# A change to a kernel

A Trainium2 kernel in Tile for eight cores. Each change is traced through the code before it is run; then its result is given, and at the end why.

## The inputs

From the reference program:

~~~python
D_MODEL = 2048
BATCH = 1
SEQ = 256
DEPTH = 1
N_META = 16
HEAD_DIM = 128
Q_BLOCK = 128
ROPE_THETA = 10000.0
EPS = 1e-6
NEG = -1e30
A_HEADS = 8
A_WIDTH = A_HEADS * HEAD_DIM
A_KV_RANK = 512
IDX_HEADS = 16
IDX_DIM = 64
TOPK_MAX = 256
B_HEADS = 8
B_WIDTH = B_HEADS * HEAD_DIM
N_GROUPS = 4
EXPERTS_PER_GROUP = 4
N_EXPERTS = N_GROUPS * EXPERTS_PER_GROUP
TOP_K_IN_GROUP = 2
D_FF_EXPERT = 512
IN_SPLITS = (A_WIDTH, A_KV_RANK, IDX_HEADS * IDX_DIM, IDX_DIM, IDX_HEADS,
             B_WIDTH, B_WIDTH, B_WIDTH, B_HEADS, D_MODEL, D_MODEL)
IN_WIDTH = (A_WIDTH + A_KV_RANK + IDX_HEADS * IDX_DIM + IDX_DIM + IDX_HEADS
            + 3 * B_WIDTH + B_HEADS + 2 * D_MODEL)
kernel_name = 'hybrid_dsa_fox_hier_moe'
_drawn_inputs = setup_float32
def setup_float32(seed: int = 0) -> dict:
    key = jax.random.key(0)
    ks = jax.random.split(key, 24)
    f32 = jnp.float32
    def nrm(k, shape, scale):
        return jax.random.normal(k, shape, f32) * scale
    def gain(k, shape):
        return 1.0 + 0.05 * jax.random.normal(k, shape, f32)
    return {
        'x': nrm(ks[0], (BATCH, SEQ, D_MODEL), 1.0),
        'meta_tokens': nrm(ks[1], (N_META, D_MODEL), 1.0),
        'g_mix': gain(ks[2], (DEPTH, D_MODEL)),
        'w_in': nrm(ks[3], (DEPTH, D_MODEL, IN_WIDTH), D_MODEL ** -0.5),
        'g_kv': gain(ks[4], (DEPTH, A_KV_RANK)),
        'w_kv_up': nrm(ks[5], (DEPTH, A_KV_RANK, 2 * A_WIDTH), A_KV_RANK ** -0.5),
        'g_idx_k': gain(ks[6], (DEPTH, IDX_DIM)),
        'b_f': 3.0 + nrm(ks[7], (DEPTH, B_HEADS), 0.5),
        'w_branch_a': nrm(ks[8], (DEPTH, A_WIDTH, D_MODEL), A_WIDTH ** -0.5),
        'w_branch_b': nrm(ks[9], (DEPTH, B_WIDTH, D_MODEL), B_WIDTH ** -0.5),
        'w_out': nrm(ks[10], (DEPTH, D_MODEL, D_MODEL), D_MODEL ** -0.5),
        'g_ffn': gain(ks[11], (DEPTH, D_MODEL)),
        'w_group': nrm(ks[12], (DEPTH, D_MODEL, N_GROUPS), D_MODEL ** -0.5),
        'b_group': nrm(ks[13], (DEPTH, N_GROUPS), 0.01),
        'w_expert': nrm(ks[14], (DEPTH, D_MODEL, N_EXPERTS), D_MODEL ** -0.5),
        'b_expert': nrm(ks[15], (DEPTH, N_EXPERTS), 0.01),
        'w_gate_e': nrm(ks[16], (DEPTH, N_EXPERTS, D_MODEL, D_FF_EXPERT), D_MODEL ** -0.5),
        'w_up_e': nrm(ks[17], (DEPTH, N_EXPERTS, D_MODEL, D_FF_EXPERT), D_MODEL ** -0.5),
        'w_down_e': nrm(ks[18], (DEPTH, N_EXPERTS, D_FF_EXPERT, D_MODEL), D_FF_EXPERT ** -0.5),
        'g_final': gain(ks[19], (D_MODEL,)),
    }
def setup_float32(seed=0):
    import zlib
    import numpy as np
    out = dict(_drawn_inputs(seed))
    spreads = {}
    factors = {'b_group': 3.516, 'b_expert': 17.9}
    for name, (base, spread) in spreads.items():
        noise = np.random.default_rng([zlib.crc32(name.encode()), seed]).standard_normal(out[name].shape)
        drawn = base * np.exp(spread * noise) if base else spread * noise
        out[name] = __import__('jax').numpy.asarray(drawn.astype(out[name].dtype))
    for name, factor in factors.items():
        out[name] = (out[name] * factor).astype(out[name].dtype)
    return out
def setup_inputs():
    return {k: jnp.asarray(v).astype(jnp.bfloat16) for k, v in setup_float32(0).items()}
~~~

## The kernel

This version passes the check below.

~~~python
import numpy as np
import ml_dtypes
import concourse.bass as bass
from concourse import mybir
BF = mybir.dt.bfloat16
F32 = mybir.dt.float32
ALU = mybir.AluOpType
ACT = mybir.ActivationFunctionType
AX = mybir.AxisListType
GROUPS = [list(range(8))]
EPS = 1e-6
NEG = -1e30
SH = ("core_a", "core_b", "hbm")
T = 272
NB = 512
CAP = 64
def input_shard_spec():
    return {
        "b_f": (None, SH),
        "w_branch_a": (None, None, SH),
        "w_branch_b": (None, None, SH),
        "w_out": (None, None, SH),
        "g_ffn": (None, SH),
        "w_group": (None, SH, None),
        "w_expert": (None, SH, None),
        "w_gate_e": (None, SH, None, None),
        "w_up_e": (None, SH, None, None),
        "w_down_e": (None, SH, None, None),
        "g_final": (SH,),
    }
def _positions():
    return np.concatenate([np.arange(16, 272), np.arange(16)])
def _rope(dim):
    half = dim // 2
    inv = 10000.0 ** (-np.arange(half, dtype=np.float64) / half)
    ang = inv[np.arange(128) % half][:, None] * _positions()[None, :]
    return np.cos(ang), np.sin(ang)
def _rot(dim):
    half = dim // 2
    r = np.zeros((128, 128))
    for m in range(128):
        if m % dim < half:
            r[m + half, m] = -1.0
        else:
            r[m - half, m] = 1.0
    return r
def _pack(packs):
    off, o = {}, 0
    for n, a in packs:
        off[n] = (o, a.shape[1])
        o += a.shape[1]
    return np.concatenate([a for _, a in packs], 1), off
def _tables():
    p = np.arange(128)
    ck, sk = _rope(128)
    ci, si = _rope(64)
    up = (p[:, None] <= p[None, :]).astype(np.float64)
    sel = (p[:, None] % 32 == p[None, :] % 32).astype(np.float64)
    r64 = _rot(64)
    dup = (p[:, None] == (p[None, :] % 64)).astype(np.float64)
    rdup = np.zeros((128, 128))
    rdup[0:64, :] = np.concatenate([r64[0:64, 0:64], r64[0:64, 0:64]], 1)
    kidx = np.tile(np.concatenate([np.arange(256.0), -np.ones(16)])[None], (128, 1))
    c1, o1 = _pack([("r64", r64), ("dup", dup), ("rdup", rdup), ("up", up), ("one", np.ones((128, 128))),
                    ("ci", ci), ("si", si)])
    c2, o2 = _pack([("sel", sel), ("kidx", kidx), ("r128", _rot(128)), ("ck", ck), ("sk", sk)])
    jm = (p[:, None] // 32 == np.arange(4)[None, :]).astype(np.float64)
    cf, of = _pack([
        ("idf", np.eye(128)), ("jm", jm), ("slot", np.where(p % 64 < CAP, p % 64 + 1.0, -1000.0)[:, None]), ("iota", np.tile(np.where(np.arange(64) < CAP, np.arange(1, 65.0), -1000.0)[None], (128, 1))),
        ("pidx", np.stack([p, p + 128.0], 1)),
    ])
    qx = np.stack([32.0 * r + (p % 32) for r in range(8)])[:, :, None]
    b = ml_dtypes.bfloat16
    return np.eye(128).astype(b), c1.astype(b), o1, c2.astype(b), o2, cf.astype(np.float32), of, qx.astype(np.float32)
def kernel(tc, ins, outs):
    nc = tc.nc
    V, S, G, PE = nc.vector, nc.scalar, nc.gpsimd, nc.tensor
    out = outs[0]
    pid = nc.sync.partition_id()
    pidv = V.partition_id()
    idn, c1n, off1, c2n, off2, cfn, foff, qxn = _tables()
    id_d, c1_d, c2_d = nc.inline_tensor(idn, name="idc"), nc.inline_tensor(c1n, name="c1"), nc.inline_tensor(c2n, name="c2")
    cf_d, qx_d = nc.inline_tensor(cfn, name="cf"), nc.inline_tensor(qxn, name="qx")
    TOK = [(128, 0), (128, 128), (16, 256)]
    from contextlib import ExitStack
    with ExitStack() as top:
        top.enter_context(tc.manual_schedule())
        main = top.enter_context(tc.sbuf_pool(name="main", bufs=1))
        psum = top.enter_context(tc.psum_pool(name="psum", bufs=8))
        def ps(shape, dt=F32):
            return psum.tile(shape, dt, name="ps", tag="ps")
        def sb(name, shape, dt=F32, **kw):
            return main.tile(shape, dt, name=name, **kw)
        ID = sb("ID", [128, 128], BF)
        C1 = sb("C1", [128, c1n.shape[1]], BF)
        C2 = sb("C2", [128, c2n.shape[1]], BF)
        CF = sb("CF", [128, cfn.shape[1]])
        def c(n, a=0, b=None):
            t, offs = (C1, off1) if n in off1 else (C2, off2)
            o, w = offs[n]
            return t[:, o + a:o + (w if b is None else b)]
        def f(n):
            o, w = foff[n]
            return CF[:, o:o + w]
        EPSC = sb("EPSC", [128, 1])
        G.memset(EPSC[:], EPS)
        S.preload_act_table_set("natural_log_exp_and_others")
        MH = sb("MH", [128, 2])
        G.memset(MH[:], -0.5)
        def rsqrt(dst, src, tmp, scale=1.0, bias=0.0):
            S.activation(tmp, src, ACT.Ln, scale=scale, bias=bias)
            S.activation(dst, tmp, ACT.Exp, scale=-0.5)
        WU0 = sb("WU0", [128, 16, NB], BF)
        XX = sb("XX", [128, 4096 + 16 * T], BF, tag="wu1")
        KV = sb("KV", [64, 4096 + 16 * T], BF, tag="wg1")
        WB = sb("WB", [128, 2, 8, 256], BF, tag="WB")
        WBA, WBB = WB[:, 0], WB[:, 1]
        WO = sb("WO", [128, 16, 256], BF)
        WR = sb("WR", [128, 2, 20], BF)
        WRf = sb("WRf", [128, 2, 20])
        XO = sb("XO", [128, 2, 256], BF)
        GF = sb("GF", [128, 256], BF)
        GL = sb("GL", [128, 256], BF)
        RB = sb("RB", [128, 20], BF)
        gates = [sb(f"gate{b}", [128, 2, 256], BF) for b in range(2)]
        mB = sb("mB", [128, 2, 256])
        X = XX[:, 0:4096].rearrange("p (t d) -> p t d", t=2)
        xT = XX[:, 4096:].rearrange("p (k t) -> p k t", k=16)
        XM = sb("XM", [128, 2048], BF, tag="wvf")
        fb = sb("fb", [128, 2, 8], BF)
        fbG = sb("fbG", [128, 8, 2, 8], BF)
        wkvu = KV[:, 0:2048].rearrange("p (s c) -> p s c", s=8)
        wkvs = KV[:, 2048:4096].rearrange("p (s c) -> p s c", s=8)
        ckv_all = KV[:, 4096:4096 + 8 * T].rearrange("p (s c) -> p s c", s=8)
        csq = KV[:, 4096 + 8 * T:].rearrange("p (s c) -> p s c", s=8)
        mk = csq[0:32]
        G16 = sb("G16", [25, 128], BF)
        gT = sb("gT", [128, 25])
        bfc = sb("bfc", [128, 1], BF)
        bfcf = sb("bfcf", [128, 1])
        qx = sb("qx", [128, 1])
        win = ins["w_in"][0]
        DEPTH = 4
        SYNC = mybir.DependencyInfo(mybir.DependencyClass.Sync, mybir.DependencyReason.DATA)
        queue = []
        def ld(o, i, eng=None, throttle=True):
            d = (eng or nc.sync).dma_start(out=o, in_=i)
            if throttle and len(queue) >= DEPTH:
                tc.add_manual_dep(d.ins, queue[-DEPTH].ins.name, SYNC, reason="pace loads")
            queue.append(d)
        def wload(tile_ap, cols, step):
            src = cols.rearrange("(k p) c -> p k c", p=128)
            n = src.shape[1]
            for k in range(0, n, step):
                ld(tile_ap[:, k:k + step, :], src[:, k:k + step, :])
        V.memset(G16[:], 0.0)
        G.memset(XM[:], 0.0)
        ld(G16[0:16, :], ins["g_mix"][0].rearrange("(k p) -> k p", p=128), nc.scalar, False)
        ld(G16[16:24, 0:64], ins["g_kv"][0].rearrange("(k p) -> k p", p=64), nc.scalar, False)
        ld(G16[24:25, 0:64], ins["g_idx_k"][:, :], nc.scalar, False)
        ld(ID[:], id_d[:, :], nc.scalar, False)
        for hf in range(2):
            cs = slice(hf * 1024, hf * 1024 + 1024)
            for t in range(2):
                ld(X[:, t, cs], ins["x"][0, t * 128:(t + 1) * 128, cs], None, False)
            if hf == 0:
                ld(XM[0:16, :], ins["meta_tokens"][:, :], None, False)
        wkw = sb("wkw", [128, 16, 80], BF)
        wload(wkw[:], win[:, 2560:2640], 8)
        ld(C1[:], c1_d[:, :])
        ld(CF[:], cf_d[:, :])
        WQ = sb("WQ", [128, 4, 16, 128], BF, tag="wd1")
        wqi, wqa, wqb, wkb = [WQ[:, i] for i in range(4)]
        wload(wqi, win[:, bass.ds(pid * 128 + 1536, 128)], 4)
        ld(fb[:], win[bass.ds(pid * 256, 256), 5712:5720].rearrange("(k p) c -> p k c", p=128))
        wckv = sb("wckv", [128, 16, 64], BF)
        wload(wckv[:], win[:, bass.ds(pid * 64 + 1024, 64)], 8)
        ld(qx[:], qx_d[bass.ds(pid, 1), :, :].rearrange("a p m -> p (a m)"))
        ld(C2[:], c2_d[:, :])
        kvs = ins["w_kv_up"][0].rearrange("(s p) c -> p s c", p=64)
        ld(wkvu[:, :, 0:128], kvs[:, :, bass.ds(pid * 128, 128)])
        ld(wkvu[:, :, 128:256], kvs[:, :, bass.ds(pid * 128 + 1024, 128)])
        wload(wqa, win[:, bass.ds(pid * 128, 128)], 4)
        ld(bfc[:], ins["b_f"][0].partition_broadcast(128))
        wvf = sb("wvf", [128, 16, 129], BF, tag="wvf")
        wload(wvf[:, :, 0:128], win[:, bass.ds(pid * 128 + 4688, 128)], 4)
        wload(wqb, win[:, bass.ds(pid * 128 + 2640, 128)], 4)
        wload(wkb, win[:, bass.ds(pid * 128 + 3664, 128)], 4)
        junk = sb("junk", [128, 2, 2048], BF, tag="wd0")
        warm = sb("warm", [128, 512], BF, tag="nb")
        V.memset(warm[:], 0.0)
        ss, sq = sb("ss", [128, 3]), sb("sq", [128, 2, 3])
        V.memset(sq[:], 0.0)
        fl = sb("fl", [128, 3])
        V.memset(fl[:], 0.0)
        for i in range(9):
            p = ps([128, 512])
            PE.matmul(p[:], warm[:, 0:128], warm[:], start=True, stop=True)
        H = [slice(0, 1024), slice(1024, 2048)]
        def squares(eng, src, a, j):
            o = junk[0:src.shape[0], 0 if eng is S else 1, H[a]]
            if eng is S:
                S.activation(o, src, ACT.Square, accum_out=sq[0:src.shape[0], a, j:j + 1])
            else:
                V.scalar_tensor_tensor(o, src, 1.0, src, op0=ALU.mult, op1=ALU.mult, accum_out=sq[0:src.shape[0], a, j:j + 1])
        squares(S, X[:, 0, H[0]], 0, 0)
        squares(V, X[:, 1, H[0]], 0, 1)
        squares(S, XM[0:16, H[0]], 0, 2)
        G.tensor_copy(XO[:, 0, :], X[:, 0, bass.ds(G.partition_id() * 256, 256)])
        G.tensor_copy(XO[:, 1, :], X[:, 1, bass.ds(G.partition_id() * 256, 256)])
        p = ps([128, 25], BF)
        PE.transpose(p[:], G16[:], ID[0:25, 0:25])
        V.tensor_copy(gT[:], p[:])
        for k in range(16):
            t = ps([128, T], BF)
            for i in range(2):
                PE.transpose(t[:, i * 128:(i + 1) * 128], X[:, i, k * 128:(k + 1) * 128], ID[:])
            PE.matmul(t[:, 256:272], XM[:, k * 128:(k + 1) * 128], ID[:, 0:16], is_transpose=True)
            if k % 2 == 0:
                V.tensor_scalar(xT[:, k, :], t[:], gT[:, k:k + 1], None, op0=ALU.mult)
            else:
                S.activation(xT[:, k, :], t[:], ACT.Copy, scale=gT[:, k:k + 1])
        squares(S, X[:, 0, H[1]], 1, 0)
        squares(V, X[:, 1, H[1]], 1, 1)
        squares(V, XM[0:16, H[1]], 1, 2)
        V.tensor_tensor(ss[:], sq[:, 0, :], sq[:, 1, :], op=ALU.add)
        def project(w, n):
            p = ps([128, n])
            for k in range(16):
                PE.matmul(p[:], w[:, k, :], xT[:, k, 0:n], start=(k == 0), stop=(k == 15))
            return p
        def rope(dst, raw, rot, cos, sin, n, nm):
            p = ps([128, n])
            PE.matmul(p[:], rot, raw[:], start=True, stop=True)
            t1 = sb("t1" + nm, [128, n], BF, tag="t1", bufs=2)
            t2 = sb("t2" + nm, [128, n], BF, tag="t2", bufs=2)
            V.tensor_tensor(t1[:], raw[:], cos, op=ALU.mult)
            V.tensor_tensor(t2[:], p[:], sin, op=ALU.mult)
            V.tensor_tensor(dst[:], t1[:], t2[:], op=ALU.add)
        pk = ps([80, T])
        for k in range(16):
            PE.matmul(pk[:], wkw[:, k, :], xT[:, k, :], start=(k == 0), stop=(k == 15))
        ksq = sb("ksq", [64, T], BF)
        S.activation(ksq[:], pk[0:64, :], ACT.Square, scale=0.125)
        wiT = sb("wiT", [80, 256])
        S.activation(wiT[64:80, :], pk[64:80, 0:256], ACT.Copy)
        p = ps([128, T])
        for i, (n, o) in enumerate(TOK):
            PE.matmul(p[:, o:o + n], ss[0:n, i:i + 1].to_broadcast([n, 128]), f("idf")[0:n, 0:n], start=True, stop=True)
        pm = ps([64, T])
        PE.matmul(pm[:], c("one")[0:64, 0:64], ksq[:], start=True, stop=True)
        msb = sb("msb", [128, T], tag="msb")
        rsb = sb("rsb", [128, T])
        epsb = sb("epsb", [64, T])
        V.tensor_scalar(epsb[:], p[0:64, :], EPS / 2048, EPS * EPS, op0=ALU.mult, op1=ALU.add)
        krs = sb("krs", [64, T], tag="krs")
        V.tensor_tensor(krs[:], pm[:], epsb[:], op=ALU.add)
        rsqrt(krs[:], krs[:], krs[:])
        rsqrt(rsb[:], p[:], msb[:], 1 / 2048, EPSC[:, 0:1])
        rs3 = sb("rs3", [128, 3])
        rsqrt(rs3[:], ss[:], rs3[:], 1 / 2048, EPSC[:, 0:1])
        rsq = sb("rsq", [128, 2])
        mine = sb("mine", [128, T], BF)
        cm = sb("cm", [128, 2, T], BF)
        kin = sb("kin", [64, T], BF)
        V.scalar_tensor_tensor(kin[:], pk[0:64, :], gT[0:64, 24:25], krs[:], op0=ALU.mult, op1=ALU.mult)
        pq = project(wqi, 256)
        p1, p2 = ps([128, T]), ps([128, T])
        PE.matmul(p1[:], c("dup")[0:64, :], kin[:], start=True, stop=True)
        PE.matmul(p2[:], c("rdup")[0:64, :], kin[:], start=True, stop=True)
        kc_i, ks_i, kiR = sb("kc_i", [128, T], BF), sb("ks_i", [128, T], BF), sb("kiR", [128, T], BF)
        V.tensor_tensor(kc_i[:], p1[:], c("ci"), op=ALU.mult)
        V.tensor_tensor(ks_i[:], p2[:], c("si"), op=ALU.mult)
        V.tensor_tensor(kiR[:], kc_i[:], ks_i[:], op=ALU.add)
        qi = sb("qi", [128, 256], BF)
        S.activation(qi[:], pq[:], ACT.Copy)
        q_send = sb("q_send", [128, 256], BF)
        rope(q_send, qi, c("r64"), c("ci", 0, 256), c("si", 0, 256), 256, "qi")
        V.tensor_scalar(rsq[:], rs3[:, 0:2], 128 ** -0.5, None, op0=ALU.mult)
        ckv_send = sb("ckv_send", [64, T], BF)
        p = ps([64, T])
        for k in range(16):
            PE.matmul(p[:], wckv[:, k, :], xT[:, k, :], start=(k == 0), stop=(k == 15))
        V.tensor_tensor(ckv_send[:], p[:], rsb[0:64, :], op=ALU.mult)
        q_all = sb("q_all", [128, 8, 32], BF)
        with tc.collective(replica_groups=GROUPS, shared_outs=[q_all[:], ckv_all, fbG[:]], sems=3) as cc:
            i0 = cc.remote_dma_broadcast_einops(q_all[:], q_send[:].rearrange("p (s q) -> p s q", s=8), remote_sem=cc.sems[0],
                                                rearrange="R p S q -> S p R q")
            i2 = cc.remote_dma_broadcast_einops(fbG[:], fb[:], remote_sem=cc.sems[2], repeat="R p k h -> S p R k h")
            i1 = cc.remote_dma_broadcast_einops(ckv_all, ckv_send[:], remote_sem=cc.sems[1],
                                                repeat="R p f -> S p R f")
            cc.wait_inc(cc.sems[0], i0, acquire=[q_all[:]])
            cc.wait_inc(cc.sems[2], i2, acquire=[fbG[:]])
            cc.wait_inc(cc.sems[1], i1, acquire=[ckv_all])
        wio = sb("wio", [80, 4, 32])
        V.tensor_copy(wio[64:80], wiT[64:80, bass.ds(pidv * 32, 32)].unsqueeze(1).to_broadcast([16, 4, 32]))
        p = ps([128, 16])
        PE.matmul(p[:], wio[64:80].rearrange("p j q -> p (j q)"), f("idf")[64:80, 64:80], start=True, stop=True)
        own = sb("own", [128, 16])
        V.tensor_copy(own[:], p[:])
        prod = sb("prod", [128, 2, 2, 4])
        wsel = sb("wsel", [128, 4])
        for gh in range(2):
            V.tensor_tensor(prod[:, gh], own[:].rearrange("p (gl j gh) -> p gh gl j", gl=2, j=4, gh=2)[:, gh],
                            f("jm").unsqueeze(1).to_broadcast([128, 2, 4]), op=ALU.mult)
        V.tensor_reduce(wsel[:], prod[:].rearrange("p a b j -> p (a b) j"), axis=AX.X, op=ALU.add)
        selw = sb("selw", [128, 4, 128], BF)
        for g in range(4):
            V.tensor_scalar(selw[:, g, :], c("sel"), wsel[:, g:g + 1], None, op0=ALU.mult)
        V.tensor_scalar(mine[:], c("kidx"), qx[:, 0:1], NEG, op0=ALU.is_gt, op1=ALU.mult)
        for r in range(8):
            if r % 2:
                V.tensor_scalar(wkvs[:, r, :], wkvu[:, r, :], gT[0:64, 16 + r:17 + r], None, op0=ALU.mult)
            else:
                S.activation(wkvs[:, r, :], wkvu[:, r, :], ACT.Copy, scale=gT[0:64, 16 + r:17 + r])
        p_s = ps([128, T])
        pg4, rl4 = [], []
        for g in range(4):
            e, gl = g // 2, g % 2
            p = ps([128, T])
            for j in range(4):
                PE.matmul(p[32 * j:32 * j + 32, :], q_all[64 * e:64 * e + 64, gl * 4 + j, :], kiR[64 * e:64 * e + 64, :],
                          start=True, stop=True, tile_position=(64 * e, 32 * j))
            pg4.append(p)
        for g in range(4):
            r = sb("relu", [128, T], BF, bufs=4)
            if g % 2:
                V.tensor_scalar(r[:], pg4[g][:], 0.0, None, op0=ALU.max)
            else:
                S.activation(r[:], pg4[g][:], ACT.Relu)
            rl4.append(r)
        for g in range(4):
            PE.matmul(p_s[:], selw[:, g, :], rl4[g][:], start=(g == 0), stop=(g == 3))
        score = sb("score", [128, T])
        V.tensor_tensor(score[:], p_s[:], mine[:], op=ALU.add)
        pq = project(wqa, 256)
        qa, qaR = sb("qa", [128, 256], BF), sb("qaR", [128, 256], BF)
        S.activation(qa[:], pq[:], ACT.Copy)
        pqr = ps([128, 256])
        PE.matmul(pqr[:], c("r128"), qa[:], start=True, stop=True)
        work = [sb(f"work{i}", [128, T]) for i in range(2)]
        m8 = sb("m8", [128, 9, 8])
        cur = score
        t1q, t2q = sb("t1qa", [128, 256], BF, tag="t1", bufs=2), sb("t2qa", [128, 256], BF, tag="t2", bufs=2)
        for i in range(9):
            V.max(m8[:, i, :], cur[:])
            if i == 3:
                V.tensor_copy(wvf[:, :, 128:129].rearrange("p k o -> p (k o)"),
                              fbG[:].rearrange("p r k h -> p (r k) h")[:, :, bass.ds(pidv, 1)].rearrange("p k o -> p (k o)"))
            if i == 4 or i == 5:
                V.tensor_scalar(cm[:, i - 4, :], c("kidx"), f("pidx")[:, i - 4:i - 3], NEG, op0=ALU.is_gt, op1=ALU.mult)
            if i == 6:
                V.tensor_tensor(t1q[:], qa[:], c("ck", 0, 256), op=ALU.mult)
            if i == 7:
                V.tensor_tensor(qaR[:], t1q[:], t2q[:], op=ALU.add)
            if i < 8:
                V.match_replace(work[i % 2][:], m8[:, i, :], cur[:], -3e38)
                cur = work[i % 2]
            if i == 6:
                V.tensor_tensor(t2q[:], pqr[:], c("sk", 0, 256), op=ALU.mult)
        thr = sb("thr", [128, 1])
        V.tensor_scalar(thr[:], m8[:, 8, 3:4], -1e29, None, op0=ALU.max)
        k_send = sb("k_send", [32, T], BF)
        V.tensor_scalar(k_send[:], score[0:32, :], thr[0:32, 0:1], NEG, op0=ALU.is_lt, op1=ALU.mult)
        S.activation(csq, ckv_all, ACT.Square, scale=512 ** -0.5)
        p = ps([128, T])
        for r in range(8):
            PE.matmul(p[:], c("one")[0:64, :], csq[:, r, :], start=(r == 0), stop=(r == 7))
        p3 = ps([128, 3])
        for i, (n, o) in enumerate(TOK):
            for r in range(8):
                PE.matmul(p3[0:n, i:i + 1], csq[:, r, o:o + n], c("one")[0:64, 0:1], start=(r == 0), stop=(r == 7))
        crs, crs3 = sb("crs", [128, T]), sb("crs3", [128, 3])
        rsqrt(crs[:], p[:], crs[:], 1.0, EPSC[:, 0:1])
        rsqrt(crs3[:, 0:2], p3[:, 0:2], crs3[:, 0:2], 1.0, EPSC[:, 0:1])
        rsqrt(crs3[0:16, 2:3], p3[0:16, 2:3], crs3[0:16, 2:3], 1.0, EPSC[0:16, 0:1])
        pka = ps([128, T])
        for r in range(8):
            PE.matmul(pka[:], wkvs[:, r, 0:128], ckv_all[:, r, :], start=(r == 0), stop=(r == 7))
        va = sb("va", [128, 3, 128], BF)
        for i, (n, o) in enumerate(TOK):
            p = ps([128, 128])
            for r in range(8):
                PE.matmul(p[0:n, :], ckv_all[:, r, o:o + n], wkvs[:, r, 128:256], start=(r == 0), stop=(r == 7))
            S.activation(va[0:n, i, :], p[0:n, :], ACT.Copy, scale=crs3[0:n, i:i + 1])
        ka, kaR = sb("ka", [128, T], BF), sb("kaR", [128, T], BF)
        V.tensor_tensor(ka[:], pka[:], crs[:], op=ALU.mult)
        V.tensor_copy(bfcf[:], bfc[:])
        vb = sb("vb", [128, 3, 128], BF)
        for i, (n, o) in enumerate(TOK):
            p = ps([128, 129])
            for k in range(16):
                PE.matmul(p[0:n, :], xT[:, k, o:o + n], wvf[:, k, :], start=(k == 0), stop=(k == 15))
            S.activation(vb[0:n, i, :], p[0:n, 0:128], ACT.Copy, scale=rs3[0:n, i:i + 1])
            V.tensor_scalar(fl[0:n, i:i + 1], p[0:n, 128:129], rs3[0:n, i:i + 1], bfcf[0:n, 0:1], op0=ALU.mult, op1=ALU.add)
        rope(kaR, ka, c("r128"), c("ck"), c("sk"), T, "ka")
        with tc.collective(replica_groups=GROUPS, shared_outs=[mk], sems=1) as cc:
            i0 = cc.remote_dma_broadcast_einops(mk, k_send[:], remote_sem=cc.sems[0], repeat="R p f -> S p R f")
            cc.wait_inc(cc.sems[0], i0, acquire=[mk])
        fa, lf, lh = sb("fa", [128, 3]), sb("lf", [128, 3]), sb("lh", [128, 2, 3], BF)
        V.scalar_tensor_tensor(fa[:], fl[:], -1.0, fl[:], op0=ALU.mult, op1=ALU.max)
        S.activation(fa[:], fa[:], ACT.Exp, scale=-1.0)
        S.activation(fa[:], fa[:], ACT.Ln, bias=1.0)
        V.scalar_tensor_tensor(lf[:], fl[:], 0.0, fa[:], op0=ALU.min, op1=ALU.subtract)
        V.tensor_copy(lh[:, 0, :], lf[:])
        V.tensor_tensor(lh[:, 1, :], lf[:], lh[:, 0, :], op=ALU.subtract)
        TILES = [[0, 2], [0, 1, 2]]
        def softmax(srcs, scales, nm):
            mx, sm = sb("mx" + nm, [128, 2]), sb("sm" + nm, [128, 2])
            pe = [sb("pe" + nm, [128, T], BF, bufs=2) for t in range(2)]
            for t in range(2):
                V.tensor_reduce(mx[:, t:t + 1], srcs[t], axis=AX.X, op=ALU.max, negate=True)
                if scales is not None:
                    V.tensor_tensor(mx[:, t:t + 1], mx[:, t:t + 1], scales[:, t:t + 1], op=ALU.mult)
                S.activation(pe[t][:], srcs[t], ACT.Exp, bias=mx[:, t:t + 1], scale=1.0 if scales is None else scales[:, t:t + 1],
                             accum_out=sm[:, t:t + 1])
            for t in range(2):
                V.reciprocal(sm[:, t:t + 1], sm[:, t:t + 1])
                V.tensor_scalar(pe[t][:], pe[t][:], sm[:, t:t + 1], None, op0=ALU.mult)
            return pe
        def flip(pe, nm):
            pT = [sb("pT" + nm, [128, 3, 128], BF, bufs=2) for t in range(2)]
            for t in range(2):
                pt = ps([128, 3, 128], BF)
                for i in TILES[t]:
                    n, o = TOK[i]
                    PE.transpose(pt[0:n, i, :], pe[t][:, o:o + n], ID[:])
                V.tensor_copy(pT[t][:, 0:t + 1, :], pt[:, 0:t + 1, :])
                V.tensor_copy(pT[t][0:16, 2, :], pt[0:16, 2, :])
            return pT
        def values(dst, v, pT):
            for t in range(2):
                py = ps([128, 128])
                for a, i in enumerate(TILES[t]):
                    n = TOK[i][0]
                    PE.matmul(py[:], v[0:n, i, :], pT[t][0:n, i, :], start=(a == 0), stop=(i == TILES[t][-1]))
                S.activation(dst[:, t * 128:(t + 1) * 128], py[:], ACT.Copy)
        GAB = sb("GAB", [128, 2, 16, 256], BF, tag="wd0")
        def gate(b, t):
            p = ps([128, 256])
            for k in range(16):
                PE.matmul(p[:], GAB[:, b, k, t * 128:(t + 1) * 128], xT[:, k, 0:256], start=(k == 0), stop=(k == 15))
            gp = sb("gp", [128, 256], bufs=2)
            V.tensor_tensor(gp[:], p[:], rsb[:, 0:256], op=ALU.mult)
            S.activation(gates[b][:, t, :], gp[:], ACT.Tanh, scale=0.5)
        wload(GAB[:, 0], win[:, bass.ds(pid * 256 + 5720, 256)], 4)
        wload(GAB[:, 1], win[:, bass.ds(pid * 256 + 7768, 256)], 4)
        wload(WBA, ins["w_branch_a"][0], 4)
        wload(WBB, ins["w_branch_b"][0], 4)
        wload(WO[:], ins["w_out"][0], 4)
        ld(GF[:], ins["g_ffn"][0].partition_broadcast(128))
        ld(RB[:, 0:4], ins["b_group"][0].partition_broadcast(128))
        ld(RB[:, 4:20], ins["b_expert"][0].partition_broadcast(128))
        ld(WR[:, :, 0:4], ins["w_group"][0].rearrange("(k p) c -> p k c", p=128))
        ld(WR[:, :, 4:20], ins["w_expert"][0].rearrange("(k p) c -> p k c", p=128))
        ld(GL[:], ins["g_final"][:].partition_broadcast(128))
        WG0 = sb("WG0", [128, 16, NB], BF, tag="wg0")
        wload(WG0[:], ins["w_gate_e"][0, 0], 2)
        wload(WU0[:], ins["w_up_e"][0, 0], 2)
        ya_send, yb_send = sb("ya_send", [128, 256], BF), sb("yb_send", [128, 256], BF)
        pA = [ps([128, T]) for t in range(2)]
        for t in range(2):
            PE.matmul(pA[t][:], qaR[:, t * 128:(t + 1) * 128], kaR[:], start=True, stop=False)
            for j in range(4):
                PE.matmul(pA[t][32 * j:32 * j + 32, :], ID[0:32, 0:32], mk[:, 4 * t + j, :], start=False, stop=True, tile_position=(0, 32 * j))
        peA = softmax([a[:] for a in pA], rsq, "A")
        pq = project(wqb, 256)
        qb = sb("qb", [128, 256], BF)
        S.activation(qb[:], pq[:], ACT.Copy)
        pTA = flip(peA, "A")
        values(ya_send, va, pTA)
        pkb = project(wkb, T)
        kb = sb("kb", [128, T], BF)
        V.tensor_tensor(kb[:], pkb[:], rsb[:], op=ALU.mult)
        pc = ps([128, T])
        parts = [(0, 128, [(0, 128, "up"), (2, 16, "one")]), (128, 128, [(0, 128, "one"), (1, 128, "up"), (2, 16, "one")]),
                 (256, 16, [(2, 16, "up")])]
        for o, w, terms in parts:
            terms = [(a, i, n, m) for i, n, m in terms for a in range(2)]
            for x, (a, i, n, m) in enumerate(terms):
                PE.matmul(pc[:, o:o + w], lh[0:n, a, i:i + 1].to_broadcast([n, 128]), c(m)[0:n, 0:w], start=(x == 0), stop=(x == len(terms) - 1))
        nb = sb("nb", [128, 2, T], tag="nb")
        for t in range(2):
            V.tensor_tensor(nb[:, t, :], cm[:, t, :], pc[:], op=ALU.subtract)
        lg = [sb("lg", [128, T], bufs=2) for t in range(2)]
        for t in range(2):
            p = ps([128, T])
            PE.matmul(p[:], qb[:, t * 128:(t + 1) * 128], kb[:], start=True, stop=True)
            V.scalar_tensor_tensor(lg[t][:], p[:], rsq[:, t:t + 1], nb[:, t, :], op0=ALU.mult, op1=ALU.add)
        peB = softmax([a[:] for a in lg], None, "B")
        gate(0, 0)
        pTB = flip(peB, "B")
        values(yb_send, vb, pTB)
        gate(0, 1)
        ybG = sb("ybG", [128, 8, 256], BF, tag="tybG")
        yaG = sb("yaG", [128, 8, 256], BF, tag="tyaG")
        with tc.collective(replica_groups=GROUPS, shared_outs=[yaG[:], ybG[:]], sems=2) as cc:
            i0 = cc.remote_dma_broadcast_einops(yaG[:], ya_send[:], remote_sem=cc.sems[0], repeat="R p f -> S p R f")
            i1 = cc.remote_dma_broadcast_einops(ybG[:], yb_send[:], remote_sem=cc.sems[1], repeat="R p f -> S p R f")
            cc.wait_inc(cc.sems[0], i0, acquire=[yaG[:]])
            cc.wait_inc(cc.sems[1], i1, acquire=[ybG[:]])
        gate(1, 0)
        gate(1, 1)
        mG = sb("mG", [128, 8, 2, 256], BF, tag="wd0")
        m_send = sb("m_send", [128, 2, 256], BF)
        mA = sb("mA", [128, 2, 256], tag="nb")
        for t in range(2):
            p = ps([128, 256])
            for h in range(8):
                PE.matmul(p[:], WBA[:, h, t * 128:(t + 1) * 128], yaG[:, h, :], start=(h == 0), stop=(h == 7))
            V.scalar_tensor_tensor(mA[:, t, :], gates[0][:, t, :], 1.0, p[:], op0=ALU.add, op1=ALU.mult)
        for t in range(2):
            p = ps([128, 256])
            for h in range(8):
                PE.matmul(p[:], WBB[:, h, t * 128:(t + 1) * 128], ybG[:, h, :], start=(h == 0), stop=(h == 7))
            V.scalar_tensor_tensor(mB[:, t, :], gates[1][:, t, :], 1.0, p[:], op0=ALU.add, op1=ALU.mult)
            V.tensor_tensor(m_send[:, t, :], mA[:, t, :], mB[:, t, :], op=ALU.add)
        WG1 = sb("WG1", [128, 16, NB], BF, tag="wg1")
        WU1 = sb("WU1", [128, 16, NB], BF, tag="wu1")
        WG, WU = [WG0, WG1], [WU0, WU1]
        wload(WG1[:], ins["w_gate_e"][0, 1], 2)
        wload(WU1[:], ins["w_up_e"][0, 1], 2)
        WD1 = sb("WD1", [128, 4, 2048], BF, tag="wd1")
        wds = [ins["w_down_e"][0, e].rearrange("(k p) c -> p k c", p=128) for e in range(2)]
        for k in range(4):
            for n in range(2):
                ld(WD1[:, k, n * 1024:(n + 1) * 1024], wds[1][:, k, n * 1024:(n + 1) * 1024])
        with tc.collective(replica_groups=GROUPS, shared_outs=[mG[:]], sems=2) as cc:
            for t in range(2):
                i0 = cc.remote_dma_broadcast_einops(mG[:, :, t, :], m_send[:, t, :], remote_sem=cc.sems[t], repeat="R p q -> S p R q")
            for t in range(2):
                cc.wait_inc(cc.sems[t], i0, acquire=[mG[:, :, t, :]])
        h_own = main.tile([128, 2, 256], F32, name="h_own")
        u = main.tile([128, 2, 256], F32, name="u")
        u_send = main.tile([128, 2, 256], BF, name="u_send")
        rl_send = main.tile([128, 2, 21], F32, name="rl_send")
        hsq = main.tile([128, 256], F32, name="hsq", tag="krs")
        V.tensor_copy(WRf[:], WR[:])
        uT = main.tile([128, 2, 256], F32, name="uT", tag="wckv")
        uG = main.tile([128, 8, 2, 256], BF, name="uG", tag="WO")
        rlG = main.tile([128, 8, 42], F32, name="rlG")
        po = [ps([128, 256]) for t in range(2)]
        for a in range(2):
            for t in range(2):
                for r in range(8):
                    PE.matmul(po[t][:], mG[:, r, a, t * 128:(t + 1) * 128], WO[:, 2 * r + a, :], start=(a == 0 and r == 0), stop=(a == 1 and r == 7))
        WD0 = main.tile([128, 4, 2048], BF, name="WD0", tag="wd0")
        WD = [WD0, WD1]
        for k in range(4):
            for n in range(2):
                ld(WD0[:, k, n * 1024:(n + 1) * 1024], wds[0][:, k, n * 1024:(n + 1) * 1024])
        for t in range(2):
            V.scalar_tensor_tensor(h_own[:, t, :], po[t][:], 0.5, XO[:, t, :], op0=ALU.mult, op1=ALU.add)
            V.tensor_tensor(u[:, t, :], h_own[:, t, :], GF[:], op=ALU.mult)
            S.activation(hsq[:], h_own[:, t, :], ACT.Square, accum_out=rl_send[:, t, 20:21])
            pu = ps([128, 2, 128])
            for d in range(2):
                PE.transpose(pu[:, d, :], u[:, t, d * 128:(d + 1) * 128], f("idf"))
            V.tensor_copy(uT[:, :, t * 128:(t + 1) * 128], pu[:])
            p = ps([128, 20])
            for d in range(2):
                PE.matmul(p[:], uT[:, d, t * 128:(t + 1) * 128], WRf[:, d, :], start=(d == 0), stop=(d == 1))
            V.tensor_copy(rl_send[:, t, 0:20], p[:])
            S.activation(u_send[:, t, :], u[:, t, :], ACT.Copy)
        with tc.collective(replica_groups=GROUPS, shared_outs=[uG[:], rlG[:]], sems=2) as cc:
            i1 = cc.remote_dma_broadcast_einops(rlG[:], rl_send[:].rearrange("p t c -> p (t c)"), remote_sem=cc.sems[1],
                                                repeat="R p f -> S p R f")
            i0 = cc.remote_dma_broadcast_einops(uG[:], u_send[:], remote_sem=cc.sems[0], repeat="R p t q -> S p R t q")
            cc.wait_inc(cc.sems[1], i1, acquire=[rlG[:]])
            rl = main.tile([128, 2, 21], F32, name="rl")
            V.tensor_reduce(rl[:].rearrange("p t c -> p (t c)"), rlG[:].rearrange("p r c -> p c r"), axis=AX.X, op=ALU.add)
            rs2 = main.tile([128, 2], F32, name="rs2")
            V.tensor_scalar(rs2[:], rl[:, :, 20], 1 / 2048, EPS, op0=ALU.mult, op1=ALU.add)
            G.tensor_tensor(rs2[:], rs2[:], MH[:], op=ALU.pow)
            cc.wait_inc(cc.sems[0], i0, acquire=[uG[:]])
        lgt = main.tile([128, 2, 20], F32, name="lgt")
        for t in range(2):
            V.scalar_tensor_tensor(lgt[:, t, :], rl[:, t, 0:20], rs2[:, t:t + 1], RB[:], op0=ALU.mult, op1=ALU.add)
        gm = main.tile([128, 2], F32, name="gm")
        V.tensor_reduce(gm[:], lgt[:, :, 0:4], axis=AX.X, op=ALU.max)
        gd = main.tile([128, 2, 4], F32, name="gd")
        V.tensor_tensor(gd[:], lgt[:, :, 0:4], gm[:].unsqueeze(2).to_broadcast([128, 2, 4]), op=ALU.subtract)
        gneg = main.tile([128, 2, 4], F32, name="gneg")
        V.tensor_scalar(gneg[:], gd[:], 0.0, NEG, op0=ALU.is_lt, op1=ALU.mult)
        em = main.tile([128, 2, 16], F32, name="em")
        e8 = main.tile([128, 2, 8], F32, name="e8")
        mskb = main.tile([128, 2, 16], BF, name="mskb")
        ew = main.tile([128, 2, 16], F32, name="ew")
        den = main.tile([128, 2], F32, name="den")
        V.tensor_tensor(em[:].rearrange("p t (g e) -> p (t g) e", g=4), lgt[:, :, 4:20].rearrange("p t (g e) -> p t g e", g=4),
                        gneg[:].rearrange("p t g -> p (t g)").unsqueeze(2).to_broadcast([128, 8, 4]), op=ALU.add)
        for t in range(2):
            V.max(e8[:, t, :], em[:, t, :])
        V.tensor_tensor(mskb[:], em[:], e8[:, :, 1:2].to_broadcast([128, 2, 16]), op=ALU.is_ge)
        vv = main.tile([128, 2, 16], F32, name="vv")
        for t in range(2):
            p = ps([128, 16])
            if t == 1:
                PE.matmul(p[:], c("one"), mskb[:, 0, :], start=True, stop=False)
            PE.matmul(p[:], c("up", 0, 128), mskb[:, t, :], start=(t == 0), stop=True)
            V.tensor_tensor(vv[:, t, :], p[:], mskb[:, t, :], op=ALU.mult)
        pn = ps([128, 16])
        for t in range(2):
            PE.matmul(pn[:], c("one"), mskb[:, t, :], start=(t == 0), stop=(t == 1))
        vo = main.tile([128, 2, 2], F32, name="vo")
        V.tensor_copy(vo[:], vv[:, :, bass.ds(pidv * 2, 2)])
        D = main.tile([128, 2, 2, 64], BF, name="D")
        for t in range(2):
            for e in range(2):
                V.tensor_scalar(D[:, t, e, :], f("iota"), vo[:, t, e:e + 1], rs2[:, t:t + 1], op0=ALU.is_equal, op1=ALU.mult)
        xg = main.tile([128, 16, 128], BF, name="xg", tag="tyaG")
        for b in range(4):
            p = ps([128, 4, 128])
            for i in range(4):
                k = b * 4 + i
                for t in range(2):
                    PE.matmul(p[:, i, :], uG[:, k // 2, t, (k % 2) * 128:(k % 2) * 128 + 128], D[:, t].rearrange("p e s -> p (e s)"),
                              start=(t == 0), stop=(t == 1))
            if b % 2:
                V.tensor_copy(xg[:, b * 4:b * 4 + 4, :], p[:])
            else:
                S.activation(xg[:, b * 4:b * 4 + 4, :], p[:], ACT.Copy)
        fullest = main.tile([128, 1], mybir.dt.int32, name="fullest")
        V.tensor_reduce(fullest[:], pn[:], axis=AX.X, op=ALU.max)
        ge = main.tile([128, 2, 4], F32, name="ge")
        S.activation(ge[:], gd[:], ACT.Exp)
        gs = main.tile([128, 2], F32, name="gs")
        V.tensor_reduce(gs[:], ge[:], axis=AX.X, op=ALU.add)
        V.tensor_tensor(ew[:], em[:], e8[:, :, 0:1].to_broadcast([128, 2, 16]), op=ALU.subtract)
        S.activation(ew[:], ew[:], ACT.Exp)
        V.tensor_tensor(ew[:], ew[:], mskb[:], op=ALU.mult)
        V.tensor_reduce(den[:], ew[:], axis=AX.X, op=ALU.add)
        V.tensor_tensor(den[:], den[:], gs[:], op=ALU.mult)
        V.reciprocal(den[:], den[:])
        gt = main.tile([128, 2, 16], BF, name="gt")
        for t in range(2):
            V.tensor_scalar(gt[:, t, :], ew[:, t, :], den[:, t:t + 1], 0.5, op0=ALU.mult, op1=ALU.mult)
        GR = main.tile([128, 8, 256], BF, name="GR", tag="tybG")
        mx16 = main.tile([128, 2, 2, 16, 64], BF, name="mx16", tag="WB")
        for i, src, eng in ((0, mskb, G), (1, gt, V)):
            eng.tensor_copy(mx16[:, i].rearrange("p t e s -> p (t e) s"),
                          src[:].rearrange("p t e -> p (t e)").unsqueeze(2).to_broadcast([128, 32, 64]))
        py = [ps([128, 512]) for _ in range(4)]
        act = [main.tile([128, 4, 64], BF, name=f"act{e}") for e in range(2)]
        for e in range(2):
            pg, pu2 = ps([128, 4, 64]), ps([128, 4, 64])
            for w, p in ((WG[e], pg), (WU[e], pu2)):
                for ft in range(4):
                    for k in range(16):
                        PE.matmul(p[:, ft, :], w[:, k, ft * 128:(ft + 1) * 128], xg[:, k, e * 64:(e + 1) * 64],
                                  start=(k == 0), stop=(k == 15))
            th = main.tile([128, 4, 64], F32, name="th", tag="lg", bufs=2)
            S.activation(th[:], pg[:], ACT.Tanh, scale=0.5)
            V.scalar_tensor_tensor(th[:], th[:], 1.0, pg[:], op0=ALU.add, op1=ALU.mult)
            V.tensor_tensor(act[e][:], th[:], pu2[:], op=ALU.mult)
        mx8 = mx16[:].rearrange("p i t (r e) s -> p i t r (e s)", e=2)
        for r in range(8):
            mr, gr = [mx8[:, 0, t, r] for t in range(2)], [mx8[:, 1, t, r] for t in range(2)]
            p1, p2 = ps([128, 256]), ps([128, 256])
            PE.matmul(p1[:], mr[0], c("up", 0, 256), start=True, stop=False)
            PE.matmul(p1[:, 128:256], mr[1], c("up", 0, 128), start=False, stop=True)
            for t in range(2):
                PE.matmul(p2[:, t * 128:(t + 1) * 128], gr[t], ID[:], start=True, stop=True)
            g2 = main.tile([128, 256], F32, name="g2", tag="gp", bufs=2)
            S.activation(g2[:], p2[:], ACT.Copy)
            V.scalar_tensor_tensor(GR[:, r, :], p1[:], f("slot"), g2[:], op0=ALU.is_equal, op1=ALU.mult)
        ys = main.tile([128, 8, 256], BF, name="ys", tag="wvf")
        for e in (1, 0):
            for ft in range(4):
                for n in range(4):
                    PE.matmul(py[n][64 * e:64 * e + 64, :], act[e][:, ft, :], WD[e][:, ft, n * 512:(n + 1) * 512],
                              start=(ft == 0), stop=(ft == 3), tile_position=(0, 64 * e))
        for n in range(4):
            dst = ys[:, 2 * n:2 * n + 2, :].rearrange("p s c -> p (s c)")
            if n % 2:
                V.tensor_copy(dst, py[n][:])
            else:
                S.activation(dst, py[n][:], ACT.Copy)
        for i in range(11):
            p = ps([128, 512])
            PE.matmul(p[:], WD0[:, 0, 0:128], WD0[:, 0, 0:512], start=True, stop=True)
        yR = main.tile([128, 8, 256], BF, name="yR")
        with tc.collective(replica_groups=GROUPS, shared_outs=[yR[:]], sems=1) as cc:
            i0 = cc.remote_dma_broadcast_einops(yR[:], ys[:], remote_sem=cc.sems[0], rearrange="R p S c -> S p R c")
            cc.wait_inc(cc.sems[0], i0, acquire=[yR[:]])
        def further(off):
            vo2 = main.tile([128, 2, 2], F32, name="vo2", bufs=1)
            V.tensor_scalar(vo2[:], vo[:], -float(off), None, op0=ALU.add)
            D2 = main.tile([128, 2, 2, 64], BF, name="D2", tag="D2")
            for t in range(2):
                for e in range(2):
                    V.tensor_scalar(D2[:, t, e, :], f("iota"), vo2[:, t, e:e + 1], rs2[:, t:t + 1], op0=ALU.is_equal, op1=ALU.mult)
            xg2 = main.tile([128, 16, 128], BF, name="xg2", tag="tyaG")
            for b in range(4):
                p = ps([128, 4, 128])
                for i in range(4):
                    k = b * 4 + i
                    for t in range(2):
                        PE.matmul(p[:, i, :], uG[:, k // 2, t, (k % 2) * 128:(k % 2) * 128 + 128], D2[:, t].rearrange("p e s -> p (e s)"),
                                  start=(t == 0), stop=(t == 1))
                V.tensor_copy(xg2[:, b * 4:b * 4 + 4, :], p[:])
            a2 = [main.tile([128, 4, 64], BF, name=f"a2{e}") for e in range(2)]
            for e in range(2):
                pg, pu2 = ps([128, 4, 64]), ps([128, 4, 64])
                for w, p in ((WG[e], pg), (WU[e], pu2)):
                    for ft in range(4):
                        for k in range(16):
                            PE.matmul(p[:, ft, :], w[:, k, ft * 128:(ft + 1) * 128], xg2[:, k, e * 64:(e + 1) * 64],
                                      start=(k == 0), stop=(k == 15))
                th = main.tile([128, 4, 64], F32, name="th", tag="lg", bufs=2)
                S.activation(th[:], pg[:], ACT.Tanh, scale=0.5)
                V.scalar_tensor_tensor(th[:], th[:], 1.0, pg[:], op0=ALU.add, op1=ALU.mult)
                V.tensor_tensor(a2[e][:], th[:], pu2[:], op=ALU.mult)
            ys2 = main.tile([128, 8, 256], BF, name="ys2", tag="wvf")
            for n in range(4):
                p = ps([128, 512])
                for e in range(2):
                    for ft in range(4):
                        PE.matmul(p[64 * e:64 * e + 64, :], a2[e][:, ft, :], WD[e][:, ft, n * 512:(n + 1) * 512],
                                  start=(ft == 0), stop=(ft == 3), tile_position=(0, 64 * e))
                V.tensor_copy(ys2[:, 2 * n:2 * n + 2, :].rearrange("p s c -> p (s c)"), p[:])
            yR2 = main.tile([128, 8, 256], BF, name="yR2", tag="tyaG")
            with tc.collective(replica_groups=GROUPS, shared_outs=[yR2[:]], sems=1) as cc:
                i0 = cc.remote_dma_broadcast_einops(yR2[:], ys2[:], remote_sem=cc.sems[0], rearrange="R p S c -> S p R c")
                cc.wait_inc(cc.sems[0], i0, acquire=[yR2[:]])
            sl2 = main.tile([128, 1], F32, name="sl2")
            V.tensor_scalar(sl2[:], f("slot"), float(off), None, op0=ALU.add)
            ph = [ps([128, 256]) for t in range(2)]
            for r in range(8):
                p1, p2 = ps([128, 256]), ps([128, 256])
                PE.matmul(p1[:], mx8[:, 0, 0, r], c("up", 0, 256), start=True, stop=False)
                PE.matmul(p1[:, 128:256], mx8[:, 0, 1, r], c("up", 0, 128), start=False, stop=True)
                for t in range(2):
                    PE.matmul(p2[:, t * 128:(t + 1) * 128], mx8[:, 1, t, r], ID[:], start=True, stop=True)
                g2 = main.tile([128, 256], F32, name="g2", tag="gp", bufs=2)
                V.tensor_copy(g2[:], p2[:])
                gr2 = main.tile([128, 256], BF, name="gr2", tag="gr2")
                V.scalar_tensor_tensor(gr2[:], p1[:], sl2[:, 0:1], g2[:], op0=ALU.is_equal, op1=ALU.mult)
                for t in range(2):
                    PE.matmul(ph[t][:], gr2[:, t * 128:(t + 1) * 128], yR2[:, r, :], start=(r == 0), stop=(r == 7))
            for t in range(2):
                V.tensor_tensor(h_own[:, t, :], h_own[:, t, :], ph[t][:], op=ALU.add)
        most = nc.values_load(fullest[0:1, 0:1], min_val=0, max_val=256)
        with tc.If(most > CAP):
            for off in range(CAP, 256, CAP):
                further(off)
        o_send = main.tile([128, 2, 256], BF, name="o_send")
        hf = main.tile([128, 2, 256], F32, name="hf", tag="u")
        OO = main.tile([128, 2, 8, 256], BF, name="OO", tag="wg0")
        s_send = main.tile([128, 2], F32, name="s_send")
        sG = main.tile([128, 2, 8], F32, name="sG")
        of = main.tile([128, 2, 8, 256], BF, name="of", tag="wg1")
        sf = main.tile([128, 2], F32, name="sf")
        for t in range(2):
            p = ps([128, 256])
            for r in range(8):
                PE.matmul(p[:], GR[:, r, t * 128:(t + 1) * 128], yR[:, r, :], start=(r == 0), stop=(r == 7))
            V.tensor_tensor(hf[:, t, :], p[:], h_own[:, t, :], op=ALU.add)
            S.activation(hsq[:], hf[:, t, :], ACT.Square, accum_out=s_send[:, t:t + 1])
            V.tensor_tensor(o_send[:, t, :], hf[:, t, :], GL[:], op=ALU.mult)
        with tc.collective(replica_groups=GROUPS, shared_outs=[OO[:], sG[:]], sems=4) as cc:
            for t in range(2):
                i1 = cc.remote_dma_broadcast_einops(sG[:, t], s_send[:, t:t + 1], remote_sem=cc.sems[2 + t], repeat="R p q -> S p (R q)")
                i0 = cc.remote_dma_broadcast_einops(OO[:, t], o_send[:, t, :], remote_sem=cc.sems[t], repeat="R p q -> S p R q")
            for t in range(2):
                cc.wait_inc(cc.sems[2 + t], i1, acquire=[sG[:, t]])
                V.tensor_reduce(sf[:, t:t + 1], sG[:, t], axis=AX.X, op=ALU.add)
                V.tensor_scalar(sf[:, t:t + 1], sf[:, t:t + 1], 1 / 2048, EPS, op0=ALU.mult, op1=ALU.add)
                G.tensor_tensor(sf[:, t:t + 1], sf[:, t:t + 1], MH[:, 0:1], op=ALU.pow)
                cc.wait_inc(cc.sems[t], i0, acquire=[OO[:, t]])
        for t in range(2):
            for q in range(2):
                cs = slice(q * 4, q * 4 + 4)
                if q == 0:
                    V.tensor_scalar(of[:, t, cs], OO[:, t, cs, :], sf[:, t:t + 1], None, op0=ALU.mult)
                else:
                    S.activation(of[:, t, cs], OO[:, t, cs, :], ACT.Copy, scale=sf[:, t:t + 1])
                (nc.sync if q == 0 else nc.scalar).dma_start(
                    out=out[0, t * 128:(t + 1) * 128, q * 1024:(q + 1) * 1024], in_=of[:, t, cs].rearrange("p r c -> p (r c)"))
~~~

## The check

Each version is built for the chip and then run in the instruction-level simulator with its race detector on. The run must end, and the outputs must be finite and agree with the reference within bounds. A version can fail by a data race, a semaphore race, a deadlock, NaN or inf, wrong values, a read of memory that it has not written, or a refusal by the build. The simulator fills memory that was never written with NaN and refuses most reads of bytes that still belong to an earlier tile. Tile gives a tile its slot at its first write; tiles of one tag take their slots in the order in which the code first writes them, while other ready work may be reordered; a deadlock over slots is found when the kernel is built.

## Change 1, to the kernel above

~~~diff
--- before.py
+++ after.py
@@ -670,26 +670,14 @@
                 for n in range(4):
                     PE.matmul(py[n][64 * e:64 * e + 64, :], act[e][:, ft, :], WD[e][:, ft, n * 512:(n + 1) * 512],
                               start=(ft == 0), stop=(ft == 3), tile_position=(0, 64 * e))
-        for n in range(4):
-            dst = ys[:, 2 * n:2 * n + 2, :].rearrange("p s c -> p (s c)")
-            if n % 2:
-                V.tensor_copy(dst, py[n][:])
-            else:
-                S.activation(dst, py[n][:], ACT.Copy)
-        for i in range(11):
-            p = ps([128, 512])
-            PE.matmul(p[:], WD0[:, 0, 0:128], WD0[:, 0, 0:512], start=True, stop=True)
-        yR = main.tile([128, 8, 256], BF, name="yR")
-        with tc.collective(replica_groups=GROUPS, shared_outs=[yR[:]], sems=1) as cc:
-            i0 = cc.remote_dma_broadcast_einops(yR[:], ys[:], remote_sem=cc.sems[0], rearrange="R p S c -> S p R c")
-            cc.wait_inc(cc.sems[0], i0, acquire=[yR[:]])
-        def further(off):
-            vo2 = main.tile([128, 2, 2], F32, name="vo2", bufs=1)
-            V.tensor_scalar(vo2[:], vo[:], -float(off), None, op0=ALU.add)
+        sl2 = main.tile([128, 1], F32, name="sl2")
+        def further():
+            V.tensor_scalar(vo[:], vo[:], -float(CAP), None, op0=ALU.add)
+            V.tensor_scalar(sl2[:], sl2[:], float(CAP), None, op0=ALU.add)
             D2 = main.tile([128, 2, 2, 64], BF, name="D2", tag="D2")
             for t in range(2):
                 for e in range(2):
-                    V.tensor_scalar(D2[:, t, e, :], f("iota"), vo2[:, t, e:e + 1], rs2[:, t:t + 1], op0=ALU.is_equal, op1=ALU.mult)
+                    V.tensor_scalar(D2[:, t, e, :], f("iota"), vo[:, t, e:e + 1], rs2[:, t:t + 1], op0=ALU.is_equal, op1=ALU.mult)
             xg2 = main.tile([128, 16, 128], BF, name="xg2", tag="tyaG")
             for b in range(4):
                 p = ps([128, 4, 128])
@@ -723,8 +711,6 @@
             with tc.collective(replica_groups=GROUPS, shared_outs=[yR2[:]], sems=1) as cc:
                 i0 = cc.remote_dma_broadcast_einops(yR2[:], ys2[:], remote_sem=cc.sems[0], rearrange="R p S c -> S p R c")
                 cc.wait_inc(cc.sems[0], i0, acquire=[yR2[:]])
-            sl2 = main.tile([128, 1], F32, name="sl2")
-            V.tensor_scalar(sl2[:], f("slot"), float(off), None, op0=ALU.add)
             ph = [ps([128, 256]) for t in range(2)]
             for r in range(8):
                 p1, p2 = ps([128, 256]), ps([128, 256])
@@ -742,8 +728,22 @@
                 V.tensor_tensor(h_own[:, t, :], h_own[:, t, :], ph[t][:], op=ALU.add)
         most = nc.values_load(fullest[0:1, 0:1], min_val=0, max_val=256)
         with tc.If(most > CAP):
-            for off in range(CAP, 256, CAP):
-                further(off)
+            V.tensor_copy(sl2[:], f("slot"))
+            with tc.For_i(0, 256 // CAP - 1):
+                further()
+        for n in range(4):
+            dst = ys[:, 2 * n:2 * n + 2, :].rearrange("p s c -> p (s c)")
+            if n % 2:
+                V.tensor_copy(dst, py[n][:])
+            else:
+                S.activation(dst, py[n][:], ACT.Copy)
+        for i in range(11):
+            p = ps([128, 512])
+            PE.matmul(p[:], WD0[:, 0, 0:128], WD0[:, 0, 0:512], start=True, stop=True)
+        yR = main.tile([128, 8, 256], BF, name="yR")
+        with tc.collective(replica_groups=GROUPS, shared_outs=[yR[:]], sems=1) as cc:
+            i0 = cc.remote_dma_broadcast_einops(yR[:], ys[:], remote_sem=cc.sems[0], rearrange="R p S c -> S p R c")
+            cc.wait_inc(cc.sems[0], i0, acquire=[yR[:]])
         o_send = main.tile([128, 2, 256], BF, name="o_send")
         hf = main.tile([128, 2, 256], F32, name="hf", tag="u")
         OO = main.tile([128, 2, 8, 256], BF, name="OO", tag="wg0")
~~~

### Trace

1. Hunks in order.
   - Hunk 1 removes the four copies of `py[n]` into `ys`, the 11 filler matmuls and the `yR` collective from before `further`. It hoists `sl2` out, drops `vo2`, makes `further` take no argument and makes it rewrite `vo` and `sl2` in place. `D2` reads `vo` directly.
   - Hunk 2 drops the per-call `sl2` creation and its write from `f("slot")` plus `off`.
   - Hunk 3 replaces the Python loop over `off` by `V.tensor_copy(sl2[:], f("slot"))` and `tc.For_i(0, 256 // CAP - 1)`. The removed copies, fillers and `yR` collective follow the `If`.
   - Touched: PSUM tag `ps` (8 slots), tags `wvf`, `tyaG`, `D2`, the tiles `vo`, `sl2`, `h_own`, and the semaphore of the `yR2` collective.

2. Loop arithmetic. `256 // 64 - 1` = 3 trips. Before, `off` took 64, 128, 192, and `D2` compared `f("iota")` with `vo - off`. Now trip 0 subtracts 64 before use, trip 1 brings it to 128, trip 2 to 192. The values are integers of at most 256 in F32, so repeated subtraction is exact. An unselected token has `vo` = 0 and becomes -64, -128, -192; iota runs 1 to 64, so it matches nothing. The three comparisons are the same as before.

3. `sl2`. Written as `f("slot")` (p % 64 + 1) by the `tensor_copy`, then plus 64 at the head of each trip: slot+64, slot+128, slot+192. These equal the old `f("slot") + off`. The first read is the addition in trip 0, preceded by the copy inside the same `If`. No NaN is read. Shape [128,1] F32 matches on both sides.

4. Does mutating `vo` hurt another reader? `vo` is read by the eight-operand-set `D[:, t, e, :]` loop, which stands before the `If` and on V, and by `further`. After the `If` no line names `vo`. Both writer and earlier readers are V instructions on tracked tiles, so the write after read is ordered by Tile. Nothing is left to spoil if the branch is skipped.

5. Carried state across trips: `vo`, `sl2` and `h_own` are all read and written by every trip. The default back edge is a drain plus an all-engine barrier, then a semaphore reset, then another barrier, so trip 1 sees what trip 0 left. `h_own` gets `ph[t]` added once per trip, as before.

6. PSUM occupancy is the largest new pressure. `py` is four tiles of [128,512] F32, 2 KiB per partition each, four banks, now held through the `If`. Four slots remain of eight. Walk one trip:
   - `xg2`: one `p` per b, [128,4,128] F32, one bank each, freed by `V.tensor_copy`; up to four fit.
   - e = 0: `pg`, `pu2` two slots; e = 1: two more; freed by the `th` and `a2` operations.
   - `ys2`: one `p` per n, freed by V.
   - final stage, r = 0: `p1`, `p2`, then `ph[0]`, `ph[1]` at their first writes: 4 of 4. r = 1: `p1` needs a slot; `p1` of r = 0 is released by the `gr2` operation and `p2` by the `g2` copy, neither of which waits on r = 1. r = 7 is the same.
   - End: `ph` are released by the two adds into `h_own`.
   The peak is 4 + 4 = 8, exactly full.

7. Can that exact fit form a cycle? A cycle would need the release of r's `p1` or `p2` to depend on r+1's matmul. `gr2` has one slot, and r+1's `gr2` waits for r's `ph` matmuls, which precede r+1's `ph` matmuls on PE. `ph` needs only slots, which are there from r = 0, since everything from the `ys2` stage drains through V without PE work of a later stage. Slots come from a free pool rather than a fixed rotation, so the held `py` does not block a named slot. No cycle.

8. Other PSUM holders at the `If`: `pn` is last read by `fullest`; the `p1`/`p2` of the `GR` loop are last read by `g2` and `GR`. All those readers are written before the `If`. The four banks can be clear on entry. Two live tiles never share a bank, so `py` stays intact and `start=True` in `further` clears bits only in its own bank.

9. Tag `wvf`, one slot. `ys = main.tile(...)` is still called before the `If`, but its first write is now after. The slot is taken at the first write, so `ys2` in each trip takes it, releases after its collective, and `ys` takes it afterwards. Earlier holder `wvf` ended with the `vb` matmuls. No inversion results, because no instruction writes `ys` before the loop.

10. Tag `tyaG`: `xg` is last read by the `WG`/`WU` matmuls, before the `If`. In a trip `xg2` precedes `yR2`; `yR2` is last read by the `ph` matmuls. The next trip's `xg2` follows the back edge. `OO` on `wg0` and `of` on `wg1` still come after the `If`, so `WG[e]` survive it. `WD0` (tag `wd0`) is read by the moved fillers and has no successor tile.

11. Moved code's waits. The copies read `py`, last written by PE before the `If`; the dependence is still recorded. `yR` is written by the collective and first read by the `GR` matmuls, which remain later than `cc.wait_inc(cc.sems[0], i0, acquire=[yR[:]])`. `S` and `V` operands are PSUM to SBUF, legal as before. When the branch is skipped, the sequence is simply the old one.

12. Do all cores agree on the branch? `fullest` comes from `pn`, summed from `mskb`, computed from `rlG`, which every core receives in the same r order. All eight take the same path, so the collective inside cannot strand a core.

13. Is the branch even taken? 256 tokens with two of 16 experts average 32 per expert; `b_expert` has a spread near 0.18. A maximum over 64 is not evident but cannot be computed from the page.

14. A collective inside `tc.For_i`, if taken: could a fast core's trip-1 signal reach a core still in trip 0 and be erased by its semaphore reset? Data needs the receiver's readiness, so data increments are held back; a ready signal itself could come early. How the collective's semaphores are treated at the back edge is not on the printed lines, and the Trainium skill does not say. It stays an open risk, not a finding.

15. SBUF: `vo2` disappears and `sl2` remains a 4-byte-wide column; no growth.

16. Weighing. Values, tags, slots and waits all close. The riskiest new access is `py` held over `further`, closed by the release of `p1` and `p2` through `g2` and `gr2` each r, leaving the peak at eight. The residual doubt is the collective in a run-time loop. The forecast is that the version passes.

Verdict before the run: it passes the check (chance of passing: 75 in 100).

### Result

The version deadlocked.

~~~text
concourse.bass_interp.DeadlockException: Deadlock detected!
Tile ps_1648 (needed by I-1626, BassTileConditionalBlock from kernel.py::730) is waiting for a slot of tag 'ps' (without tag= or offset=, a tile's tag is its name) of pool 'psum' (bufs=8); only 4 of that tag's slots are held (by ps_1232, ps_1233, ps_1234, ps_1235), but this control-flow block can't start until as many are free as its body uses.
If the tiles on a line above must be live at the same time, raise bufs= for their tag or give some of them another tag.
Core 0, ins I-2104, InstActivation from kernel.py::739 deadlocked waiting for instruction I-1968, InstTensorCopy from kernel.py::709 to start in instruction I-2104
Core 0, ins I-2104, InstActivation from kernel.py::739 deadlocked waiting for instruction I-1626, BassTileConditionalBlock from kernel.py::730 to start in instruction I-2104
Core 0, ins I-2105, InstTensorCopy from kernel.py::737 deadlocked waiting for instruction I-1968, InstTensorCopy from kernel.py::709 to start in instruction I-2105
Core 0, ins I-2105, InstTensorCopy from kernel.py::737 deadlocked waiting for instruction I-1626, BassTileConditionalBlock from kernel.py::730 to start in instruction I-2105
Core 0, ins I-2106, InstActivation from kernel.py::739 deadlocked waiting for instruction I-2104, InstActivation from kernel.py::739 to start in instruction I-2106
Core 0, ins I-2106, InstActivation from kernel.py::739 deadlocked waiting for instruction I-1968, InstTensorCopy from kernel.py::709 to start in instruction I-2106
Core 0, ins I-2107, InstTensorCopy from kernel.py::737 deadlocked waiting for instruction I-1968, InstTensorCopy from kernel.py::709 to start in instruction I-2107
Core 0, ins I-2107, InstTensorCopy from kernel.py::737 deadlocked waiting for instruction I-2105, InstTensorCopy from kernel.py::737 to start in instruction I-2107
[cut]
~~~

## Trying a fix

The message says that the block of line 730, `with tc.If(most > CAP):`, cannot start until as many `ps` slots are free as its body uses. Four are held, `ps_1232` to `ps_1235`, likely the four tiles of `py`, so four of eight are free. `py` is freed only by the copies into `ys` at lines 737 and 739, which stand after the block. They also wait for I-1968, line 709, the `ys2` copy, since `ys` and `ys2` share tag `wvf`. Moving those copies behind the `If` closed the cycle; the message is cut after them. Step 6's peak of four does not describe what the block reserves. One repair is to empty `py` before the block. `ys` then lives across it, so `ys2` needs another slot; `yR`, written only afterwards, lends one of 4096 bytes.

~~~diff
--- before.py
+++ after.py
@@ -671,4 +671,10 @@
                     PE.matmul(py[n][64 * e:64 * e + 64, :], act[e][:, ft, :], WD[e][:, ft, n * 512:(n + 1) * 512],
                               start=(ft == 0), stop=(ft == 3), tile_position=(0, 64 * e))
+        for n in range(4):
+            dst = ys[:, 2 * n:2 * n + 2, :].rearrange("p s c -> p (s c)")
+            if n % 2:
+                V.tensor_copy(dst, py[n][:])
+            else:
+                S.activation(dst, py[n][:], ACT.Copy)
         sl2 = main.tile([128, 1], F32, name="sl2")
         def further():
@@ -700,5 +706,5 @@
                 V.scalar_tensor_tensor(th[:], th[:], 1.0, pg[:], op0=ALU.add, op1=ALU.mult)
                 V.tensor_tensor(a2[e][:], th[:], pu2[:], op=ALU.mult)
-            ys2 = main.tile([128, 8, 256], BF, name="ys2", tag="wvf")
+            ys2 = main.tile([128, 8, 256], BF, name="ys2", tag="yR")
             for n in range(4):
                 p = ps([128, 512])
@@ -732,10 +738,4 @@
             with tc.For_i(0, 256 // CAP - 1):
                 further()
-        for n in range(4):
-            dst = ys[:, 2 * n:2 * n + 2, :].rearrange("p s c -> p (s c)")
-            if n % 2:
-                V.tensor_copy(dst, py[n][:])
-            else:
-                S.activation(dst, py[n][:], ACT.Copy)
         for i in range(11):
             p = ps([128, 512])
~~~

The copies now free all four `py` banks ahead of the block, which finds eight `ps` slots as in the passing kernel. `ys` keeps `wvf` until its send, and `ys2` ends inside the block before peers write `yR`, so neither tag forms a cycle and no byte is added. The new risk is remote writes into a slot that was a send source. A collective inside a run-time loop may hide a second fault. Passing is more likely than not. Chance of passing: 77 in 100.

The patched version passed the check.

The run confirms that the patch cures the fault: with `py` emptied ahead of the block and `ys2` on tag `yR`, the version builds and passes; it was not run on a chip. The order of the copies after the block is given up, while the loop and the late `yR` collective stay. The run does not show that the new tag was needed, since no run tested that hunk alone.

## Why change 1 failed

The deciding rule is printed in the message: a control-flow block "can't start until as many are free as its body uses". The count is taken for the block as a whole, because an `If` is scheduled as one discrete unit. Before the change, the copies out of `py` and the `yR` collective both preceded the block. So `py` had released its banks, and `ys` had released `wvf`, before the block needed either.

On a chip. The build stops while the instructions are being ordered, so no program exists and nothing reaches a chip.

The trace in hindsight. Steps 6 and 7 went wrong: "The peak is 4 + 4 = 8, exactly full" and "No cycle". They counted the fewest slots that the body could live with, one instruction at a time, and assumed that a conditional block may start on that. Step 16 rests its "Values, tags, slots and waits all close" on the same count.

Step 6's count for r = 0 is also loose: `ph` is first written after the `g2` copy has read `p2` and the `gr2` operation has read `p1`.

Step 9 stated that `ys` takes `wvf` after `ys2`, and closed with "No inversion results". That order makes the release of `py` wait for the block. Joined to step 6, it would have shown that what the block lacks is returned only after it.

In step 4 the `D` loop is 2 × 2 = 4 instructions. The collective inside `For_i` of step 14 is still in the patched version, which passed. No printed line shows whether the run took the branch, so the pass does not by itself settle that doubt.

To carry over. When a change moves the last reader of tiles whose tag the body also uses, here in PSUM, past a Tile `If`, check whether the slots still held leave the block all that its body uses, and whether that reader waits for the block, here through a tag shared with a tile written inside it.
